# A change to a kernel

A Trainium2 kernel in Tile. Each change is traced through the code before it is run; then its result is given, and at the end why.

## The inputs

From the reference program:

~~~python
D_MODEL = 1024
BATCH = 1
SEQ = 512
DEPTH = 2
N_MEM = 256
BLOCK_Q = 128
MIX_WIDTH = D_MODEL
MEM_WIDTH = D_MODEL // 4
MAIN_WIDTH = MIX_WIDTH - MEM_WIDTH
MEM_HEADS = 4
MEM_DIM = MEM_WIDTH // MEM_HEADS
MLA_V = 64
MLA_HEADS = MAIN_WIDTH // MLA_V
MLA_NOPE = 64
MLA_ROPE = 32
MLA_QK = MLA_NOPE + MLA_ROPE
Q_LORA = 384
KV_LORA = 256
ROPE_THETA = 10000.0
MAX_POS_OFFSET = 4096
FOX_DIM = 64
FOX_HEADS = MAIN_WIDTH // FOX_DIM
EPS = 1e-6
N_A = (DEPTH + 1) // 2
N_B = DEPTH // 2
A_IN = Q_LORA + KV_LORA + MLA_ROPE + MEM_WIDTH + MIX_WIDTH
B_IN = 3 * MAIN_WIDTH + FOX_HEADS + MEM_WIDTH + MIX_WIDTH
CHUNK = 64
HGRN_BLOCK = 16
SB_BLOCK = 128
N_EVEN = (DEPTH + 1) // 2
N_ODD = DEPTH // 2
A_HEADS = 4
A_DK = 128
A_DV = 128
A_QK = A_HEADS * A_DK
A_V = A_HEADS * A_DV
B_HEADS = 4
B_HD = 128
B_WIDTH = B_HEADS * B_HD
P_EVEN = 2 * A_QK + 2 * A_V + 3 * B_WIDTH
MIX_EVEN = A_V + B_WIDTH
C_HEADS = 8
C_DQK = 64
C_DV = 128
C_QK = C_HEADS * C_DQK
C_V = C_HEADS * C_DV
def setup_inputs(seed=0):
    out = dict(first_inputs(seed))
    for name, value in second_inputs(seed + 1).items():
        if name != "x":
            out[name + "_2"] = value
    return out
def setup_inputs(seed=0):
    import zlib
    import numpy as np
    out = dict(_drawn_inputs(seed))
    spreads = {}
    factors = {'norm_pre': 2.839,
     'norm_post': 4.898,
     'mem_norm': 8.0,
     'q_norm_a': 6.825,
     'kv_norm_a': 4.431,
     'ada_b_2': 2.892,
     'norm_mix_g_2': 8.0,
     'norm_ffn_g_2': 8.0,
     'hgrn_norm_g_2': 8.0,
     'odd_conv_b_2': 64.0,
     'odd_norm_g_2': 64.0,
     'ffn_conv_b_2': 21.402,
     'final_g_2': 8.195,
     'odd_conv_w_2': 5.505}
    for name, (base, spread) in spreads.items():
        noise = np.random.default_rng([zlib.crc32(name.encode()), seed]).standard_normal(out[name].shape)
        drawn = base * np.exp(spread * noise) if base else spread * noise
        out[name] = jnp.asarray(drawn.astype(out[name].dtype))
    for name, factor in factors.items():
        out[name] = (out[name] * factor).astype(out[name].dtype)
    return out
~~~

## The kernel

This version passes the check below. Parts that the changes do not touch are left out, as marked.

~~~python
from contextlib import ExitStack
import numpy as np
import concourse.bass as bass
import concourse.tile as tile
from concourse import mybir
F32 = mybir.dt.float32
F32R = mybir.dt.float32r
BF16 = mybir.dt.bfloat16
I32 = mybir.dt.int32
U8 = mybir.dt.uint8
AF = mybir.ActivationFunctionType
ALU = mybir.AluOpType
AX = mybir.AxisListType
PSUM = bass.MemoryType.PSUM
S = 512
D = 1024
KT = D // 128
# ... lines 18 to 22 left out
FULL = slice(0, S)
HALVES = (slice(0, 256), slice(256, 512))
# ... lines 25 to 27 left out
def _cols(w, idx):
    idx = np.asarray(idx)
    out = np.zeros((w.shape[0], len(idx)), w.dtype)
# ... lines 31 to 37 stand in the diff
    if by_token:
        n = UNIT // c
        return [(k, min(k + n, kt), 0, c) for k in range(0, kt, n)]
    return [(0, kt, a, a + 128) for a in range(0, c, 128)]
# ... lines 42 to 46 left out
def _r(a, b):
    return list(range(a, b))
# ... lines 49 to 52 left out
def _plan_qup():
    out = []
    for j in range(6):
        c = []
        for h in (2 * j, 2 * j + 1):
            b = 96 * h
            nope = _r(b, b + 64)
            rope = _r(b + 64, b + 96) + _r(b + 80, b + 96) + _r(b + 64, b + 80)
            c += nope + rope if h % 2 == 0 else rope + nope
        out.append(c)
    return out
def _plan_kup():
    return [_r(256 * j, 256 * j + 64) + _r(256 * j + 128, 256 * j + 192) for j in range(6)]
# ... lines 66 to 73 stand in the diff
    out = []
    for p in range(2):
        out.append(_r(1024 + 256 * p, 1280 + 256 * p))
        out.append(_r(1536 + 256 * p, 1792 + 256 * p))
        for h in (2 * p, 2 * p + 1):
            out.append(_r(512 + 128 * h, 640 + 128 * h) + _r(128 * h, 128 * h + 128))
    for p in range(2):
        out.append(_r(3072 + 256 * p, 3328 + 256 * p))
        for h in (2 * p, 2 * p + 1):
# ... lines 83 to 91 stand in the diff
def _plan_ffn_in():
    return [_r(128 * j, 128 * j + 128) + _r(2816 + 128 * j, 2944 + 128 * j) for j in range(22)]
FFN_GROUPS = [(0, 8), (8, 15), (15, 22)]
SQ4 = [_r(256 * i, 256 * i + 256) for i in range(4)]
# ... lines 96 to 98 left out
def _vecs(i):
# ... lines 100 to 117 left out
    for g in range(4):
        bf[32 * g:32 * g + 12, 0] = i["b_f"][0]
    add("b_f", bf)
    add("lb", _vec(i["hgrn_lb_2"][0]))
    add("hgrn_g", _vec(i["hgrn_norm_g_2"][0]))
    for t in range(4):
        add(f"ocw{t}", _vec(i["odd_conv_w_2"][0, t]))
# ... lines 125 to 131 stand in the diff
    add("c", _vec(i["c_2"][0]))
    return np.ascontiguousarray(np.concatenate(parts, 1))
def _consts():
    p = np.arange(128)[:, None]
# ... lines 136 to 142 stand in the diff
    inv = (np.float32(10000.0) ** (-np.arange(16, dtype=np.float32) / np.float32(16))).astype(np.float32)
    cosr = np.stack([np.tile(inv, 2), np.full(32, np.pi / 2)], 1)
    sinr = np.stack([np.concatenate([-inv, inv]), np.zeros(32)], 1)
    e = np.concatenate([cosr, sinr, cosr, sinr])
    k = np.concatenate([cosr, cosr, sinr, sinr])
    rope = np.concatenate([e, k], 1).astype(np.float32)
    rope = np.concatenate([rope, rope[:, [1, 3]] / np.float32(2 * np.pi)], 1).astype(np.float32)
    hot = np.zeros((128, 12), np.float32)
# ... lines 151 to 159 stand in the diff
    f = lambda n: np.asarray(i[n])
    a = {}
    a["xT"] = np.ascontiguousarray(f("x")[0].T.reshape(KT, 128, S).transpose(1, 0, 2))
# ... lines 163 to 165 left out
    a["c32"], a["masks"], a["lev"] = _consts()
    def put(name, w, plan, tok=()):
        a[name] = np.concatenate([_chunk(_cols(w, c), n in tok) for n, c in enumerate(plan)])
    for l in range(2):
        put(f"w_mem{l}", f("w_mem_kv")[l], [_r(0, 256), _r(256, 512)], (1,))
        put(f"w_out{l}", f("w_out")[l], SQ4)
    put("w_in0", f("w_in_a")[0], _plan_in0())
# ... lines 173 to 182 stand in the diff
        w = f("ffn_w_out_2")[l]
        a[f"w_fout{l}"] = np.concatenate(
            [_chunk(w[128 * g0:128 * g1, 256 * n:256 * n + 256]) for g0, g1 in FFN_GROUPS for n in range(4)])
# ... lines 186 to 190 left out
class _Emit:
# ... lines 192 to 194 left out
        self.cst = P("cst", 1)
        self.wst = P("wst", 2)
        self.whl = P("whl", 4)
# ... lines 198 to 200 left out
        self.vp = P("vp", 2)
        self.adap = P("adap", 1)
        self.tmp = P("tmp", 4)
        self.sm = P("sm", 4)
        self.fillers, self.late, self.soon = [], 1000, 300
        self.set_name, self.set_uses, self.early = None, [], {}
        self.ps_acc = P("ps_acc", 2, space=PSUM)
        self.ps_sc = P("ps_sc", 2, space=PSUM)
        self.ps_tr = P("ps_tr", 2, space=PSUM)
        self.ps_o = P("ps_o", 2, space=PSUM)
    def q(self, dt=F32):
        return self.quad.tile([128, 4, S], dt, name="quad", tag="quad")
# ... lines 213 to 217 left out
    def p2(self, dt=F32):
        return self.ph.tile([128, S], dt, name="ph", tag="ph")
    def h(self, dt=F32):
        return self.hd.tile([128, S], dt, name="hd", tag="hd")
# ... lines 222 to 228 stand in the diff
        o, n = VOFF[name]
        return self.vecs[:, o:o + n] if k is None else self.vecs[:, o + k:o + k + 1]
    def fill(self, n=1):
# ... lines 232 to 249 left out
    def split(self, src, out):
        hi, lo = out
        self.nc.scalar.copy(hi, src)
        self.nc.vector.tensor_tensor(lo, src, hi.bitcast(F32), op=ALU.subtract)
        return hi, lo
    def weights(self, name, off, kt, c, by_token=False, spare=False):
        nc = self.nc
        if (name, off) in self.early:
            return self.early.pop((name, off))
        units = _units(kt, c, by_token)
        got = {}
        def load(u):
            k0, k1, c0, c1 = units[u]
            kn, cn = k1 - k0, c1 - c0
            o = off + sum(128 * (b - a) * (e - d) for a, b, d, e in units[:u])
            view = lambda t: t[:, :kn * cn].rearrange("p (k c) -> p k c", c=cn)
            st = self.wst.tile([128, UNIT], F32, name="wst", tag="wst")
            d = self.ap[name]
            nc.sync.dma_start(st[:, :kn * cn], bass.AP(tensor=d.tensor, offset=d.offset + o,
# ... lines 269 to 275 stand in the diff
            nc.scalar.copy(hi[:, :kn * cn], st[:, :kn * cn])
            nc.vector.tensor_tensor(lo[:, :kn * cn], st[:, :kn * cn], hi[:, :kn * cn].bitcast(F32), op=ALU.subtract)
            return view(hi), view(lo)
        def get(k, c0, n):
            for u, (k0, k1, a, b) in enumerate(units):
                if k0 <= k < k1 and a <= c0 < b:
                    if u not in got:
                        got[u] = load(u)
                    hi, lo = got[u]
                    return hi[:, k - k0, c0 - a:c0 - a + n], lo[:, k - k0, c0 - a:c0 - a + n]
        return get, c
    def prefetch(self, *ws):
        for name, off, kt, c, by_token in ws:
# ... lines 289 to 297 left out
    def chunks(self, name, plan, kt):
        off = 0
# ... lines 300 to 303 left out
    def tile_t(self, ps, get, c0, X, sp=FULL, first=0):
        kt = len(X)
# ... lines 306 to 309 left out
    def tile_n(self, ps, get, c, X, i):
        kt = len(X)
# ... lines 312 to 315 left out
    def gemm_t(self, w, X, evac, n=S):
        get, c = w
        for i in range(c // 128):
            ps = self.acc()
            self.tile_t(ps[:, :n], get, 128 * i, X, slice(0, n))
            evac(i, ps[:, :n])
    def gemm_n(self, w, X, evac, nt=4):
        get, c = w
        for i in range(nt):
            ps = self.acc()
            self.tile_n(ps[:, :c], get, c, X, i)
            evac(i, ps[:, :c])
    def gemm_first(self, X, n, ts):
        tiles = []
        for u, ((get, c), evac) in enumerate(ts):
            for i in range(2):
                if n is None and u == 0:
                    ps = self.acc()
                else:
                    ps = self.ps_sc.tile([128, S], F32, name="sc", tag="sc")
                tiles.append((ps, get, i, evac))
        for h, sp in enumerate(HALVES):
            if n is not None:
                (get, c), evac = n
                for i in (2 * h, 2 * h + 1):
                    ps = self.acc()
                    self.tile_n(ps[:, :c], get, c, X, i)
                    evac(i, ps[:, :c])
            for ps, get, i, evac in tiles:
# ... lines 345 to 355 stand in the diff
        for i in ws:
            ws[i](0, 0, 128)
        self.prefetch(*nxt.first)
        ps = {i: self.acc() if n % 4 < 2 else self.ps_sc.tile([128, S], F32, name="sc", tag="sc") for n, i in enumerate(ws)}
        for sp in HALVES:
            for i in ws:
                self.tile_t(ps[i][:, sp], ws[i], 0, X, sp)
                with self.tc.high_priority(offset=self.soon):
                    evac(i, ps[i][:, sp], sp)
            run(sp)
    def sumsq(self, pe=False):
        return _SumSq(self, pe)
    def rstd(self, ss, dim, out=None):
# ... lines 369 to 372 left out
        self.nc.gpsimd.tensor_tensor(r, v, self.mhalf[:, :n], op=ALU.pow)
        return r
    def rows(self, cols):
        n = cols.shape[1]
        d = self.tm()[:, :128 * n]
        self.nc.vector.scalar_tensor_tensor(d.rearrange("p (i t) -> p i t", t=128),
                                            self.ident[:, None, :].to_broadcast([128, n, 128]), -1.0,
                                            cols[:, :, None].to_broadcast([128, n, 128]), op0=ALU.mult, op1=ALU.mult)
# ... lines 381 to 386 stand in the diff
        nc.vector.tensor_reduce(nm, ps[:, :n], axis=AX.X, op=ALU.max, negate=True)
        P = self.tmp.tile([128, S], F32, name="P", tag="tmp")[:, :n]
        sm = self.s(1)
        self.act(P, ps[:, :n], AF.Exp, bias=nm, accum_out=sm)
        rs = self.s(1)
        nc.vector.reciprocal(rs, sm)
        if tt in NORM_ACT:
            nc.scalar.activation(P, P, AF.Copy, scale=rs)
        else:
            nc.vector.tensor_scalar(P, P, rs, None, op0=ALU.mult)
        tr = self.ps_tr.tile([128, S], F32, name="tr", tag="tr")
# ... lines 398 to 411 left out
            ps = self.ps_sc.tile([128, S], F32, name="sc", tag="sc")
# ... lines 413 to 429 left out
        Y[j] = self.split(gate, next(self.ynew))
    def mem_attention(self, l, qm, gates, Y):
        nc = self.nc
        for j in range(2):
            PTs = []
            for e in range(2):
# ... lines 436 to 438 left out
                    ps = self.ps_sc.tile([128, S], F32, name="sc", tag="sc")
# ... lines 440 to 442 left out
                PTs.append(PT)
            po = self.pv_pair(PTs, [self.vm[l][:, m, 128 * j:128 * j + 128] for m in range(2)], 2, causal=False)
            self.gated(po, gates[6 + j], Y, 6 + j)
    def setup(self):
        nc, cst, ap = self.nc, self.cst, self.ap
        nv = ap["vecs"].shape[1]
        self.vecs = cst.tile([128, nv], F32, name="vecs")
        nc.scalar.dma_start(self.vecs, ap["vecs"])
        c32 = cst.tile([128, ap["c32"].shape[1]], F32, name="c32")
# ... lines 452 to 462 stand in the diff
    def load_x(self):
        self.x = self.cst.tile([128, KT, S], F32, name="x")
        for k in range(0, KT, 2):
# ... lines 466 to 483 stand in the diff
        p = self.ap["pos"]
        nc.scalar.dma_start(pi_, bass.AP(tensor=p.tensor, offset=p.offset, ap=[[0, 128], [1, S]]))
        pf = self.tm()
# ... lines 487 to 490 left out
        c2 = float(np.float32(np.floor((two_pi - c1) * 2 ** 21) / 2 ** 21))
        c3 = float(np.float32(two_pi - c1 - c2))
# ... lines 493 to 509 left out
    def mem_kv(self):
# ... lines 511 to 516 left out
        M = []
        mh, ml = (self.q(F32R).rearrange("p q t -> p (q t)").rearrange("p (k t) -> p k t", t=n) for _ in range(2))
        for k in range(KT):
            hi, lo = mh[:, k], ml[:, k]
# ... lines 521 to 525 left out
        self.M = M
# ... lines 527 to 529 left out
    def mem_layer(self, l):
# ... lines 531 to 537 left out
        def ev_v(i, ps):
            nc.scalar.activation(vm[:, i], ps, AF.Copy, scale=self.rmT[:, i:i + 1])
        self.gemm_t(self.weights(f"w_mem{l}", 0, KT, 256), self.M, ev_k, n=256)
        self.gemm_n(self.weights(f"w_mem{l}", KT * 128 * 256, KT, 256, True), self.M, ev_v, nt=2)
    def modulations(self):
# ... lines 543 to 546 left out
        for l in range(2):
            m = self.cst.tile([128, 48], F32, name=f"mod{l}")
            self.mod.append(m)
            for g in range(6):
                acc = [None]
                for k in range(0, KT, 2):
                    self.fillers.append(lambda l=l, g=g, k=k, acc=acc: self.ada(l, g, k, acc))
    def ada(self, l, g, k0, acc):
        nc = self.nc
        d = self.ap[f"w_ada{l}"]
        if k0 == 0:
            acc[0] = self.adap.tile([128, 1024], F32, name="ada_acc", tag="ada_acc")
        for k in (k0, k0 + 1):
            c = self.cs[:, k:k + 1]
            for u in range(2):
                st = self.adap.tile([128, 512], F32, name="ada_st", tag="ada_st", bufs=2)
                nc.sync.dma_start(st, bass.AP(tensor=d.tensor, offset=d.offset + (16 * g + 2 * k + u) * 128 * 512,
                                              ap=[[512, 128], [1, 512]]))
                a = acc[0][:, 512 * u:512 * u + 512]
# ... lines 566 to 569 left out
        if k0 < KT - 2:
            return
        ps = self.ada_ps
# ... lines 573 to 579 stand in the diff
            t = ps[:, 256 + 128 * u:384 + 128 * u]
            nc.tensor.transpose(t, e[:, 128 * u:128 * u + 128], self.ident)
            at = slice(8 * g + u, 8 * g + 8, 2)
            nc.vector.tensor_tensor(m[:, at], b[:, at], t[:, 0:128:32], op=ALU.subtract)
    def pre_norm(self, l):
        n = _PreNorm(self, l)
        for k in range(KT):
            n.add(k, FULL)
        n.run(FULL)
        return n.X, n.rT
    def scaled(self, scale=1.0):
        def ev(ps):
# ... lines 592 to 595 left out
    def gates(self, name, offs, X):
        G = [self.q(), self.q()]
        G = [G[k // 4][:, k % 4] for k in range(KT)]
        for n, o in enumerate(offs):
            def ev(i, ps):
                g = G[2 * n + i]
                self.nc.vector.tensor_tensor(g, ps, self.r, op=ALU.mult)
                self.act(g, g, AF.Silu)
            self.gemm_t(self.weights(name, o, KT, 256), X, ev)
            self.fill(2)
        return G
    def out_first(self, l, Y, nxt):
        nc = self.nc
        ss = self.sumsq()
        R = [t.rearrange("p a b -> p (a b)") for t in (self.vp.tile([128, 2, 768], F32, name="V", tag="V") for _ in range(2))]
        R = [R[k // 3][:, S * (k % 3):S * (k % 3) + S] for k in range(6)] + [self.h() for _ in range(2)]
        def ev(i, ps, sp):
# ... lines 613 to 631 left out
        nc.vector.tensor_tensor(f, ss, rT, op=ALU.mult)
        nc.vector.tensor_tensor(f, f, rT, op=ALU.mult)
        f = self.rstd(f, dim)
        nc.vector.scalar_tensor_tensor(f, f, scale, rT, op0=ALU.mult, op1=ALU.mult)
        return f
    def block_a(self, nxt):
        nc = self.nc
        X, rT = self.pre_norm(0)
# ... lines 640 to 642 left out
        offs = [o for o, _ in self.chunks("w_in0", _plan_in0(), KT)]
        W = lambda i: self.weights("w_in0", offs[i], KT, 256)
        new = self.pairs()
        CQ, CK = [], []
        ssq, ssk = self.sumsq(), self.sumsq()
        def low(dst, ss, gain):
            def ev(ps):
                g = self.v(gain, len(dst))
                hi, lo = next(new)
# ... lines 652 to 656 left out
        evq, evk = low(CQ, ssq, "q_norm"), low(CK, ssk, "kv_norm")
# ... lines 658 to 677 left out
        qm = []
        evm = self.scaled(0.125)
# ... lines 680 to 684 left out
        G = self.gates("w_in0", offs[4:], X)
        V = self.values()
        for g, (o, c) in enumerate(self.chunks("w_vup", _plan_vup(), 2)):
            def ev_v(i, ps):
                nc.scalar.activation(V[i][:, 384 * g:384 * g + 384], ps, AF.Copy, scale=fkT[:, i:i + 1])
            self.gemm_n(self.weights("w_vup", o, 2, c, True), CK, ev_v)
        Y, self.ynew = [None] * KT, self.pairs()
# ... lines 692 to 711 left out
    def values(self):
        t = [self.vp.tile([128, 2, 768], F32, name="V", tag="V") for _ in range(2)]
        return [t[i // 2][:, i % 2] for i in range(4)]
    def log_sigmoid(self, z, out):
        nc = self.nc
        nc.scalar.activation(out, z, AF.Abs)
        self.act(out, out, AF.Exp, scale=-1.0)
        self.act(out, out, AF.Ln, bias=self.one[:out.shape[0]] if out.shape[0] == 128 else 1.0)
        nc.vector.scalar_tensor_tensor(out, z, 0.0, out, op0=ALU.min, op1=ALU.subtract)
    def block_b(self, pre, nxt):
        nc = self.nc
# ... lines 723 to 763 stand in the diff
                nc.vector.tensor_scalar(lf, LF.bitcast(F32), self.hot[:, 2 * j + e:2 * j + e + 1], None, op0=ALU.mult)
                r = slice(64 * e, 64 * e + 64)
                PTs.append(self.causal_scores(QK[0][r], QK[1][r], (lf, RF)))
            po = self.pv_pair(PTs, [V[s][:, 128 * j:128 * j + 128] for s in range(4)], 4)
            self.gated(po, G[j], Y, j)
            self.fill(2)
        self.out_first(1, Y, nxt)
    def residual(self, l, which, name, base, Y, kt, nxt=None):
        b = 16 if which == "mix" else 40
        def ev(k, ps, sp=FULL):
            self.nc.vector.scalar_tensor_tensor(self.x[:, k, sp], ps, self.mod[l][:, b + k:b + k + 1],
                                                self.x[:, k, sp], op0=ALU.mult, op1=ALU.add)
            if nxt is not None:
                nxt.add(k, sp)
        if nxt is None:
# ... lines 779 to 785 stand in the diff
        ss = self.s(4)
        junk = self.tm()
        i = 0
        for ps in ps_list:
# ... lines 790 to 797 left out
        nc.gpsimd.tensor_tensor(c, ss, self.mhalf, op=ALU.pow)
        if rd is not None:
            nc.vector.tensor_tensor(c, c, rd, op=ALU.mult)
        on = self.tm().rearrange("p (i d) -> p i d", d=128)
        i = 0
        for ps in ps_list:
# ... lines 804 to 807 left out
        tr = self.ps_tr.tile([128, S], F32, name="tr", tag="tr")
# ... lines 809 to 811 left out
    def even(self, pre, nxt):
# ... lines 813 to 822 left out
        X = pre.X
        plan = _plan_even()
        offs = [o for o, _ in self.chunks("w_even", plan, KT)]
        W = lambda i: self.weights("w_even", offs[i], KT, 256, i in (0, 4, 8, 11))
        Y, self.ynew = [None] * KT, self.pairs()
        for p in range(2):
            V = self.vp.tile([128, 2, 768], F32, name="V", tag="V").rearrange("p a b -> p (a b)")
            V = V[:, :1024].rearrange("p (a b) -> p a b", b=256)
            G = []
# ... lines 832 to 835 left out
            ev_v = lambda i, ps: nc.scalar.copy(V[:, i], ps)
# ... lines 837 to 841 left out
            for u in range(2):
# ... lines 843 to 846 left out
                def ev(i, ps):
# ... lines 848 to 857 left out
        for p in range(2):
            V = self.vp.tile([128, 2, 768], F32, name="V", tag="V").rearrange("p a b -> p (a b)")
            V = V[:, :1024].rearrange("p (a b) -> p a b", b=256)
            self.gemm_n(W(8 + 3 * p), X, lambda i, ps: nc.scalar.copy(V[:, i], ps))
            for u in range(2):
                h = 2 * p + u
                q, k = (self.h() for _ in range(2))
                def ev(i, ps):
# ... lines 866 to 872 left out
    def hgrn_head(self, h, St, q, qf, k, f, V, gate, Y):
        nc = self.nc
        Sd, So = St[:, :512].rearrange("p (j t) -> p j t", t=128), St[:, 512:1280]
        nc.gpsimd.memset(Sd, 0.0)
        tot = f
        for l in range(-1, 9):
            a = q if l < 0 else qf
            if l >= 1:
# ... lines 881 to 883 left out
                kv = k.rearrange("p (b two m) -> p b two m", two=2, m=m)
                tv = tot.rearrange("p (b two) -> p b two", two=2)
                nc.vector.tensor_tensor(qv[:, :, 1], qv[:, :, 1], tv[:, :, 0:1].to_broadcast([128, nb, m]), op=ALU.mult)
                nc.vector.tensor_tensor(kv[:, :, 0], kv[:, :, 0], tv[:, :, 1:2].to_broadcast([128, nb, m]), op=ALU.mult)
                if l < 8:
                    nt = self.tm()[:, :nb]
                    nc.vector.tensor_tensor(nt, tv[:, :, 0], tv[:, :, 1], op=ALU.mult)
                    tot = nt
            ps = self.ps_sc.tile([128, S], F32, name="sc", tag="sc")
            if l < 0:
# ... lines 894 to 900 stand in the diff
                right = lambda v: v.rearrange("p (b two w) -> p b two w", two=2, w=w)[:, :, 1]
                for j in range(4):
                    t = slice(128 * j, 128 * j + 128)
# ... lines 904 to 910 stand in the diff
                    nc.tensor.matmul(ps[:, 128 * u:128 * u + 128], k[:, 128 * j:128 * j + 128],
                                     a[:, 128 * j + 128:128 * j + 256], start=True, stop=True)
                nc.scalar.copy(So[:, 0:128], ps[:, 0:128])
                nc.scalar.copy(So[:, 640:768], ps[:, 128:256])
            else:
# ... lines 916 to 918 left out
                nc.scalar.copy(So[:, 128:640], ps)
        off = {0: 0, 1: 384, 2: 640}
# ... lines 921 to 925 left out
        tr = self.head_norm([po], None)
        yt = self.tm()
        nc.vector.scalar_tensor_tensor(yt, tr, self.v("hgrn_g", h), gate, op0=ALU.mult, op1=ALU.mult)
        Y[h] = self.split(yt, next(self.ynew))
    def stick_head(self, h, q, k, V, Y):
        nc = self.nc
        L = self.q()
        A = self.q()
        po = self.ps_o.tile([128, S], F32, name="po", tag="o")
        for j in reversed(range(4)):
# ... lines 936 to 953 stand in the diff
        yt = self.tm()
        nc.scalar.copy(yt, po)
        Y[4 + h] = self.split(yt, next(self.ynew))
    def odd(self, pre, nxt):
        nc = self.nc
# ... lines 959 to 973 stand in the diff
            nc.scalar.activation(l[g], z[g], AF.Abs)
            self.act(l[g], l[g], AF.Exp, scale=-1.0)
            self.act(l[g], l[g], AF.Ln, bias=self.one[g])
            nc.vector.scalar_tensor_tensor(l[g], z[g], 0.0, l[g], op0=ALU.min, op1=ALU.subtract)
# ... lines 978 to 985 stand in the diff
                    nc.tensor.matmul(pc[:, u, t], w[g, 128 * t:128 * t + 128], self.ident[g, g], start=True, stop=True)
            nc.vector.tensor_copy(aT, pc[:, 0])
            self.act(en, pc[:, 1], AF.Exp, scale=-1.0)
        Y, self.ynew = [None] * KT, self.pairs()
        for p in range(4):
            V = self.vp.tile([128, 2, 768], F32, name="V", tag="V").rearrange("p a b -> p (a b)")
# ... lines 992 to 998 stand in the diff
                self.act(o, ps, AF.Sigmoid)
                O.append(o)
            def ev_qk(i, ps):
                c = p + 4 * i
                y = self.h()
                nc.scalar.activation(y, ps, AF.Identity, bias=self.v("ocb", c), scale=self.v("ocw3", c))
                for s in range(1, 4):
                    nc.vector.scalar_tensor_tensor(y[:, s:], ps[:, :S - s], self.v(f"ocw{3 - s}", c), y[:, s:],
                                                   op0=ALU.mult, op1=ALU.add)
# ... lines 1008 to 1028 stand in the diff
        Wt = self.q()
        for j in range(4):
            t0 = 128 * j
            d = slice(t0, t0 + 128)
            ps = self.ps_sc.tile([128, S], F32, name="sc", tag="sc")
            nc.tensor.matmul(ps[:, t0:], k[:, d], q[:, t0:], start=True, stop=True)
            self.act(Wt[:, j, d], E[:, d], AF.Exp, bias=aT[:, j, h:h + 1])
            if j < 3:
                self.act(Wt[:, j, t0 + 128:], pm[:, t0 + 128:], AF.Exp, bias=aT[:, j, h:h + 1])
# ... lines 1038 to 1041 left out
            po = self.ps_sc.tile([128, 2, 129], F32, name="sc", tag="sc")
# ... lines 1043 to 1051 left out
        tr = self.head_norm(pieces, None, rd)
        yt = self.tm()
        nc.vector.scalar_tensor_tensor(yt, tr, self.v("odd_g", h), og, op0=ALU.mult, op1=ALU.mult)
        Y[h] = self.split(yt, next(self.ynew))
    def ffn(self, l, pre, nxt):
        nc = self.nc
        X = pre.X
        base = 0
        def pair(j, U, new):
            y = self.tm()
            def ev(i, ps):
# ... lines 1063 to 1072 left out
        for g0, g1 in FFN_GROUPS:
# ... lines 1074 to 1076 left out
            for j in range(g0 + 2 if g0 == 0 else g0, g1):
                w, ev = pair(j, U, new)
                self.gemm_t(w, X, ev)
                self.fill(2)
            base = self.residual(l, "ffn", f"w_fout{l}", base, U, g1 - g0, nxt if g1 == 22 else None)
class _SumSq:
    def __init__(self, e, pe=False):
        self.e, self.pe, self.acc, self.seen, self.last, self.ps = e, pe, None, {}, {}, {}
    def add(self, src, sp=FULL):
# ... lines 1086 to 1094 left out
        if self.acc is None:
            self.acc = e.tmp.tile([128, S], F32, name="ssacc", tag="ssacc", bufs=1)
# ... lines 1097 to 1108 left out
    def columns(self, sp):
        return self.e.ps_tr.tile([128, S], F32, name="tr", tag="tr")[:, :(sp.stop - sp.start) // 128]
# ... lines 1111 to 1119 left out
        ps = self.columns(sp)
# ... lines 1121 to 1125 left out
class _Next:
    late = False
    def __init__(self, e, name="", plan=(), first=()):
        self.e, self.X, self.new, self.ss, self.pe = e, [], e.pairs(), None, False
        offs = [o for o, _ in e.chunks(name, plan, KT)]
        self.first = [(name, offs[i], KT, len(plan[i]), t) for i, t in first]
# ... lines 1132 to 1141 left out
class _PreNorm(_Next):
    late = True
    def __init__(self, e, l, *first):
        super().__init__(e, *first)
        self.l, self.rT = l, None
    def add(self, k, sp):
        e, nc, g = self.e, self.e.nc, self.e.v(f"norm_pre{self.l}", k)
        hi, lo = self.operand(k)
        x = e.x[:, k, sp]
        nc.scalar.activation(hi[:, sp], x, AF.Copy, scale=g)
        nc.vector.scalar_tensor_tensor(lo[:, sp], x, g, hi[:, sp].bitcast(F32), op0=ALU.mult, op1=ALU.subtract)
    def run(self, sp):
        e = self.e
        for k in range(KT):
            self.square(k, sp)
        if self.rT is None:
            e.r = e.p2()
            self.rT = e.cst.tile([128, 4], F32, name=f"rT{self.l}")
        r = e.rstd(self.ss.total(sp), D, self.rT[:, sp.start // 128:sp.stop // 128])
        e.nc.scalar.copy(e.r[:, sp], e.rows(r))
class _Modulated(_Next):
    def __init__(self, e, l, which, *first):
        super().__init__(e, *first)
        self.l, self.which, self.G = l, which, None
    def run(self, sp):
        e, nc = self.e, self.e.nc
        b = 0 if self.which == "mix" else 24
        mod, n = e.mod[self.l], sp.stop - sp.start
        if self.G is None:
            self.G = e.s(8)
            nc.vector.scalar_tensor_tensor(self.G, mod[:, b + 8:b + 16], 1.0, e.v(f"{self.which}_g{self.l}"),
                                           op0=ALU.add, op1=ALU.mult)
        r = e.rows(e.rstd(self.ss.total(sp), D))
        for k in range(KT):
            hi, lo = self.operand(k)
            shift = mod[:, b + k:b + k + 1]
            u = e.tm()[:, :n]
            nc.vector.scalar_tensor_tensor(u, e.x[:, k, sp], self.G[:, k:k + 1], r, op0=ALU.mult, op1=ALU.mult)
            nc.scalar.activation(hi[:, sp], u, AF.Identity, bias=shift)
            nc.vector.scalar_tensor_tensor(lo[:, sp], u, shift, hi[:, sp].bitcast(F32), op0=ALU.add, op1=ALU.subtract)
class _Final(_Next):
    def run(self, sp):
        e, n = self.e, sp.stop - sp.start
        r = e.rows(e.rstd(self.ss.total(sp), D))
        for k in range(KT):
            y = e.tm()[:, :n]
            e.nc.vector.scalar_tensor_tensor(y, e.x[:, k, sp], e.v("final_g", k), r, op0=ALU.mult, op1=ALU.mult)
            e.nc.sync.dma_start(e.ap["out"][:, k, sp], y)
def _emit(ctx, tc, ap, stop=None):
    e = _Emit(ctx, tc, ap)
    e.setup()
    e.mem_kv()
    e.mem_layer(0)
# ... lines 1195 to 1205 stand in the diff
              ("xf1", lambda: e.ffn(1, ffn1, _Final(e)))]
    for name, f in stages:
        f()
# ... lines 1209 to 1227 left out
~~~

## The check

Each version is built for the chip and then run in the instruction-level simulator with its race detector on. The run must end, and the outputs must be finite and agree with the reference within bounds. A version can fail by a data race, a semaphore race, a deadlock, NaN or inf, wrong values, a read of memory that it has not written, or a refusal by the build. The simulator fills memory that was never written with NaN and refuses most reads of bytes that still belong to an earlier tile. Tile gives a tile its slot at its first write; tiles of one tag take their slots in the order in which the code first writes them, while other ready work may be reordered; a deadlock over slots is found when the kernel is built. The race detector takes semaphore waits and drains, with what follows from them, as order. Queue order serves between TensorE's matmuls and transposes, except in the row-tile case below; on another engine it does not order a compute instruction's write after an earlier compute instruction's read, whatever the distance. It also counts as data races, when nothing orders them, two engines on one PSUM bank and 32-partition quadrant, reads included; two matmuls from different row tiles of one tiling mode into one bank and quadrant; and two Pool instructions in which different Q7 cores both read or both write the same 16 partitions, the cores being counted from each operand's start partition. A wait on an engine's compute instruction covers its earlier compute instructions. Most reads of SBUF or PSUM bytes last written under another tensor's name are refused, padding included.

## Change 1, to the kernel above

~~~diff
--- before.py
+++ after.py
@@ -31,7 +31,7 @@
     at = idx >= 0
     out[:, at] = w[:, idx[at]]
     return out
-UNIT = 1024
+UNIT = 1088
 def _units(kt, c, by_token):
     if kt * c <= UNIT:
         return [(0, kt, 0, c)]
@@ -66,8 +66,8 @@
 def _plan_vup():
     return [sum([_r(128 * h + 64, 128 * h + 128) for h in range(6 * g, 6 * g + 6)], []) for g in range(2)]
 def _plan_in1():
-    f = (_r(2304, 2316) + [-1] * 20) * 4
-    out = [f] + [_r(1536 + 256 * i, 1792 + 256 * i) for i in range(3)]
+    out = [_r(1536 + 256 * i, 1792 + 256 * i) for i in range(3)]
+    out[2] += _r(2304, 2316)
     out += [_r(2316, 2572)] + [_r(2572 + 256 * i, 2828 + 256 * i) for i in range(4)]
     return out + [_r(128 * j, 128 * j + 128) + _r(768 + 128 * j, 896 + 128 * j) for j in range(6)]
 def _plan_even():
@@ -83,9 +83,9 @@
             out.append(_r(2048 + 128 * h, 2176 + 128 * h) + _r(2560 + 128 * h, 2688 + 128 * h))
     return out
 def _plan_odd():
-    out = [_r(3072, 3080) + [-1] * 24 + _r(3080, 3088) + [-1] * 88]
+    out = []
     for p in range(4):
-        out.append(_r(1024 + 256 * p, 1280 + 256 * p))
+        out.append(_r(1024 + 256 * p, 1280 + 256 * p) + (_r(3072, 3088) if p == 0 else []))
         out.append(_r(2048 + 256 * p, 2304 + 256 * p))
         out.append(_r(128 * p, 128 * p + 128) + _r(512 + 128 * p, 640 + 128 * p))
     return out
@@ -125,7 +125,7 @@
     add("ocb", _vec(i["odd_conv_b_2"][0]))
     gb = np.zeros((128, 1), f32)
     gb[0:8, 0] = i["odd_gate_b_2"][0, :8]
-    gb[32:40, 0] = i["odd_gate_b_2"][0, 8:]
+    gb[64:72, 0] = i["odd_gate_b_2"][0, 8:]
     add("gate_b", gb)
     add("odd_g", _vec(i["odd_norm_g_2"][0]))
     add("final_g", _vec(i["final_g_2"]))
@@ -136,7 +136,6 @@
     f = np.arange(128)[None, :]
     ident = (p == f).astype(np.float32)
     negincl = -(p >= f).astype(np.float32)
-    strict = (p < f).astype(np.float32)
     mask_st = np.where(p <= f, 0.0, NEG).astype(np.float32)
     mask_ts = np.where(f <= p, 0.0, NEG).astype(np.float32)
     mask_strict = np.where(p < f, 0.0, NEG).astype(np.float32)
@@ -151,9 +150,9 @@
     for g in range(4):
         hot[32 * g + np.arange(12), np.arange(12)] = 1.0
     c32 = np.concatenate([ident, negincl, rope, hot], 1).astype(np.float32)
-    masks = np.stack([strict, mask_st, mask_ts, mask_strict], 1).astype(np.float32)
+    masks = np.stack([mask_st, mask_ts, mask_strict], 1).astype(np.float32)
     x = p ^ f
-    lev = [(p == f)] + [(p < f) & (x >= 2 ** l) & (x < 2 ** (l + 1)) for l in range(7)]
+    lev = [(p < f) & (x >= 2 ** l) & (x < 2 ** (l + 1)) for l in range(7)] + [p == f]
     lev = np.stack(lev, 1).astype(np.float32)
     return np.ascontiguousarray(c32), np.ascontiguousarray(masks), np.ascontiguousarray(lev)
 def _pack(i):
@@ -173,10 +172,10 @@
     put("w_qup", f("w_q_up_a")[0], _plan_qup())
     put("w_kup", f("w_kv_up_a")[0], _plan_kup())
     put("w_vup", f("w_kv_up_a")[0], _plan_vup(), (0, 1))
-    put("w_in1", f("w_in_b")[0], _plan_in1(), (1, 2, 3))
+    put("w_in1", f("w_in_b")[0], _plan_in1(), (0, 1, 2))
     put("w_even", f("even_w_in_2")[0], _plan_even(), (0, 4, 8, 11))
     put("w_even_out", f("even_w_out_2")[0], SQ4)
-    put("w_odd", f("odd_w_in_2")[0], _plan_odd(), (1, 4, 7, 10))
+    put("w_odd", f("odd_w_in_2")[0], _plan_odd(), (0, 3, 6, 9))
     put("w_odd_out", f("odd_w_out_2")[0], SQ4)
     for l in range(2):
         put(f"w_fin{l}", f("ffn_w_in_2")[l], _plan_ffn_in())
@@ -222,7 +221,7 @@
     def tm(self, dt=F32):
         return self.tmp.tile([128, S], dt, name="tmp", tag="tmp")
     def s(self, n):
-        return self.sm.tile([128, n], F32, name="sm", tag=f"sm{n}")
+        return self.sm.tile([128, n], F32, name="sm", tag=f"sm{n}", bufs=4 if n <= 4 else 1)
     def acc(self):
         return self.ps_acc.tile([128, S], F32, name="acc", tag="acc")
     def v(self, name, k=None):
@@ -269,7 +268,7 @@
                                                        ap=[[kn * cn, 128], [1, kn * cn]]))
             if spare:
                 t = self.q(F32R).rearrange("p a b -> p (a b)")
-                hi, lo = t[:, :UNIT], t[:, UNIT:]
+                hi, lo = t[:, :1024], t[:, 1024:]
             else:
                 hi = self.whl.tile([128, UNIT], F32R, name="whi", tag="whi")
                 lo = self.whl.tile([128, UNIT], F32R, name="wlo", tag="wlo")
@@ -345,11 +344,13 @@
                 self.tile_t(ps[:, sp], get, 128 * i, X, sp)
         for ps, get, i, evac in tiles:
             evac(i, ps)
-    def gemm_last(self, name, off, kt, X, evac, nxt, run, first=0):
+    def gemm_last(self, name, off, kt, X, evac, nxt, run, first=0, heads_sc=False):
         W = lambda i, spare=False: self.weights(name, off + i * kt * 128 * 128, kt, 128, spare=spare)[0]
         last = 3
+        third = (self.ps_o, "o") if heads_sc else (self.ps_sc, "sc")
         for i in range(KT - last):
-            ps = self.acc() if i % 4 < 2 else self.ps_sc.tile([128, S], F32, name="sc", tag="sc")
+            pool, tag = (self.ps_acc, "acc") if i % 4 < 2 else third
+            ps = pool.tile([128, S], F32, name=tag, tag=tag)
             self.tile_t(ps, W(i), 0, X, first=first)
             evac(i, ps, FULL)
         ws = {i: W(i, True) for i in range(KT - last, KT)}
@@ -381,6 +382,11 @@
         ps = self.ps_tr.tile([128, S], F32, name="tr", tag="tr")[:, :128 * n]
         self.nc.tensor.matmul(ps, self.negones, d, start=True, stop=True)
         return ps
+    def rows_of(self, t):
+        ps = self.ps_tr.tile([128, S], F32, name="tr", tag="tr")
+        for i in range(4):
+            self.nc.tensor.transpose(ps[:, 128 * i:128 * i + 128], t[:, i], self.ident)
+        return ps
     def softmax_pt(self, PT, tt, ps, n):
         nc = self.nc
         nm = self.s(1)
@@ -452,11 +458,11 @@
         nc.scalar.dma_start(c32, ap["c32"])
         self.ident, self.negincl = c32[:, :128], c32[:, 128:256]
         self.rope_c, self.hot = c32[:, 256:262], c32[:, 262:274]
-        self.negones = cst.tile([128, 128], F32, name="negones")
-        nc.vector.memset(self.negones, -1.0)
-        self.one = cst.tile([128, 1], F32, name="one")
+        fixed = cst.tile([128, 8], F32, name="fixed")
+        negone, self.one, self.mhalf = fixed[:, 0:1], fixed[:, 1:2], fixed[:, 4:8]
+        nc.vector.memset(negone, -1.0)
+        self.negones = negone.to_broadcast([128, 128])
         nc.vector.memset(self.one, 1.0)
-        self.mhalf = cst.tile([128, 4], F32, name="mhalf")
         nc.vector.memset(self.mhalf, -0.5)
         self.mod = []
         self.km, self.vm = [], []
@@ -466,18 +472,18 @@
             self.nc.sync.dma_start(self.x[:, k:k + 2], self.ap["xT"][:, k:k + 2])
     def masks(self):
         nc, cst, ap = self.nc, self.cst, self.ap
-        self.lev = cst.tile([128, 8, 128], U8, name="lev")
+        self.lev = cst.tile([128, 7, 128], U8, name="lev")
         for i in range(2):
             lv = self.tm().rearrange("p (l t) -> p l t", t=128)
             nc.scalar.dma_start(lv, ap["lev"][:, 4 * i:4 * i + 4])
-            nc.vector.tensor_copy(self.lev[:, 4 * i:4 * i + 4], lv)
-        self.identb = cst.tile([128, 128], BF16, name="identb")
-        nc.vector.tensor_copy(self.identb, self.ident)
+            n = 4 if i == 0 else 3
+            nc.vector.tensor_copy(self.lev[:, 4 * i:4 * i + n], lv[:, :n])
+        self.identb = self.ident.bitcast(BF16).rearrange("p (t two) -> p t two", two=2)[:, :, 1]
         mk = self.tm()
-        nc.scalar.dma_start(mk, ap["masks"].rearrange("p m t -> p (m t)"))
-        masks = cst.tile([128, 4, 128], BF16, name="masks")
-        nc.vector.tensor_copy(masks.rearrange("p m t -> p (m t)"), mk)
-        self.strict, self.mask_st, self.maskb, self.maskb_strict = (masks[:, i] for i in range(4))
+        nc.scalar.dma_start(mk[:, :384], ap["masks"].rearrange("p m t -> p (m t)"))
+        masks = cst.tile([128, 3, 128], BF16, name="masks")
+        nc.vector.tensor_copy(masks.rearrange("p m t -> p (m t)"), mk[:, :384])
+        self.mask_st, self.maskb, self.maskb_strict = (masks[:, i] for i in range(3))
     def rope_tables(self):
         nc = self.nc
         pi_ = self.tm(I32)
@@ -573,7 +579,7 @@
         for u in range(4):
             nc.tensor.matmul(ps[32 * u:32 * u + 32, :256], self.negones[:, :32], acc[0][:, 256 * u:256 * u + 256],
                              start=True, stop=True)
-        e = self.adap.tile([128, 256], F32, name="ada_e", tag="ada_e")
+        e = self.adap.tile([128, 512], F32, name="ada_st", tag="ada_st", bufs=2)[:, :256]
         nc.scalar.copy(e, ps[:, :256])
         b, m = self.v(f"ada_b{l}"), self.mod[l]
         for u in range(2):
@@ -723,41 +729,45 @@
         X = pre.X
         plan = _plan_in1()
         offs = [o for o, _ in self.chunks("w_in1", plan, KT)]
-        W = lambda i: self.weights("w_in1", offs[i], KT, len(plan[i]), i in (1, 2, 3))
+        W = lambda i: self.weights("w_in1", offs[i], KT, len(plan[i]), i < 3)
         V = self.values()
         def ev_v(g):
             def ev(i, ps):
-                nc.scalar.activation(V[i][:, 256 * g:256 * g + 256], ps, AF.Copy, scale=pre.rT[:, i:i + 1])
+                r = pre.rT[:, i:i + 1]
+                nc.scalar.activation(V[i][:, 256 * g:256 * g + 256], ps[:, :256], AF.Copy, scale=r)
+                if g == 2:
+                    nc.scalar.activation(f[:, i, :, 0:12], ps[:, None, 256:268].to_broadcast([128, 4, 12]), AF.Copy,
+                                         scale=r)
             return ev
         qm = []
         evm = self.scaled(0.125)
-        self.gemm_first(X, (W(1), ev_v(0)), [(W(4), lambda i, ps: qm.append(evm(ps)))])
-        self.gemm_n(W(2), X, ev_v(1))
-        self.gemm_n(W(3), X, ev_v(2))
+        self.gemm_first(X, (W(0), ev_v(0)), [(W(3), lambda i, ps: qm.append(evm(ps)))])
+        self.gemm_n(W(1), X, ev_v(1))
+        f = self.tm().rearrange("p (i g h) -> p i g h", g=4, h=32)
+        nc.vector.memset(f, 0.0)
+        self.gemm_n(W(2), X, ev_v(2))
         LF = self.p2(F32R)
         RF = self.p2(F32R)
-        def ev_f(i, ps):
-            z, l, F, o = self.tm(), self.tm(), self.tm(), self.tm()
-            nc.vector.tensor_tensor(z, ps, self.r, op=ALU.mult)
-            nc.vector.tensor_scalar(z, z, self.v("b_f"), None, op0=ALU.add)
-            self.log_sigmoid(z, l)
-            nc.vector.memset(o, 0.0)
-            nc.vector.tensor_tensor_scan(F, l, o, 0.0, op0=ALU.add, op1=ALU.add)
-            for dst, a in ((LF, 0), (RF, 64)):
-                nc.vector.memset(dst[64 - a:128 - a].bitcast(F32), -1.0 if a == 0 else 1.0)
-                hi = self.tm(F32R)
-                nc.vector.tensor_copy(hi[a:a + 64], F[a:a + 64])
-                nc.vector.tensor_copy(dst[a:a + 32], hi[a:a + 32].bitcast(F32))
-                nc.vector.tensor_tensor(dst[a + 32:a + 64], F[a + 32:a + 64], hi[a + 32:a + 64].bitcast(F32),
-                                        op=ALU.subtract)
-        self.gemm_t(W(0), X, ev_f)
-        G = self.gates("w_in1", offs[5:9], X)
+        ps = self.rows_of(f.rearrange("p i g h -> p i (g h)"))
+        z, l, F, o = self.tm(), self.tm(), self.tm(), self.tm()
+        nc.vector.tensor_scalar(z, ps, self.v("b_f"), None, op0=ALU.add)
+        self.log_sigmoid(z, l)
+        nc.vector.memset(o, 0.0)
+        nc.vector.tensor_tensor_scan(F, l, o, 0.0, op0=ALU.add, op1=ALU.add)
+        for dst, a in ((LF, 0), (RF, 64)):
+            nc.vector.memset(dst[64 - a:128 - a].bitcast(F32), -1.0 if a == 0 else 1.0)
+            hi = self.tm(F32R)
+            nc.vector.tensor_copy(hi[a:a + 64], F[a:a + 64])
+            nc.vector.tensor_copy(dst[a:a + 32], hi[a:a + 32].bitcast(F32))
+            nc.vector.tensor_tensor(dst[a + 32:a + 64], F[a + 32:a + 64], hi[a + 32:a + 64].bitcast(F32),
+                                    op=ALU.subtract)
+        G = self.gates("w_in1", offs[4:8], X)
         Y, self.ynew = [None] * KT, self.pairs()
         self.mem_attention(1, qm, G, Y)
         evk = self.scaled(1.0)
         for j in range(6):
             QK = []
-            self.gemm_t(W(9 + j), X, lambda i, ps: QK.append((evm if i == 0 else evk)(ps)))
+            self.gemm_t(W(8 + j), X, lambda i, ps: QK.append((evm if i == 0 else evk)(ps)))
             PTs = []
             for e in range(2):
                 lf = self.h(F32R)
@@ -779,7 +789,7 @@
             for k in range(KT):
                 self.gemm_t(self.weights(name, base + k * kt * 128 * 128, kt, 128), Y, lambda i, ps: ev(k, ps))
         else:
-            self.gemm_last(name, base, kt, Y, ev, nxt, nxt.run)
+            self.gemm_last(name, base, kt, Y, ev, nxt, nxt.run, heads_sc=name == "w_odd_out")
         return base + kt * 128 * 1024
     def head_norm(self, ps_list, cols, rd=None):
         nc = self.nc
@@ -894,7 +904,7 @@
                 for j in range(4):
                     t = slice(128 * j, 128 * j + 128)
                     nc.tensor.matmul(ps[:, t], k[:, t], a[:, t], start=True, stop=True)
-                nc.vector.copy_predicated(Sd, self.lev[:, 0:1].to_broadcast([128, 4, 128]),
+                nc.vector.copy_predicated(Sd, self.ident.bitcast(I32)[:, None].to_broadcast([128, 4, 128]),
                                           ps.rearrange("p (j t) -> p j t", t=128))
             elif l < 7:
                 w, n = 2 ** l, 64 // 2 ** l
@@ -904,7 +914,7 @@
                     nc.tensor.matmul(ps[:, 64 * j:64 * j + 64], k[:, t], right(a[:, t]), start=True, stop=True)
                 nc.vector.copy_predicated(
                     Sd.rearrange("p j (b two w) -> p j b two w", two=2, w=w)[:, :, :, 1],
-                    right(self.lev[:, l + 1])[:, None].to_broadcast([128, 4, n, w]),
+                    right(self.lev[:, l])[:, None].to_broadcast([128, 4, n, w]),
                     ps[:, :256].rearrange("p (j b w) -> p j b w", j=4, w=w))
             elif l == 7:
                 for u, j in ((0, 0), (1, 2)):
@@ -936,18 +946,17 @@
             a = 128 * j
             d = slice(a, a + 128)
             ps = self.ps_sc.tile([128, S], F32, name="sc", tag="sc")
-            nc.tensor.matmul(ps[:, a:], k[:, d], q[:, a:], start=True, stop=True)
+            nc.tensor.matmul(ps[:, a:], k[:, d], q[:, a:], start=True, stop=False)
+            nc.tensor.matmul(ps[:, d], self.identb, self.maskb_strict, start=False, stop=True)
             e = self.tm()
             nc.scalar.activation(e[:, a:], ps[:, a:], AF.Abs)
             self.act(e[:, a:], e[:, a:], AF.Exp, scale=-1.0)
             self.act(e[:, a:], e[:, a:], AF.Ln, bias=self.one)
             nc.vector.scalar_tensor_tensor(L[:, j, a:], ps[:, a:], 0.0, e[:, a:], op0=ALU.max, op1=ALU.add)
-            nc.vector.tensor_tensor(L[:, j, d], L[:, j, d], self.strict, op=ALU.mult)
             for m in range(3, j, -1):
                 nc.tensor.matmul(ps[:, 128 * m:], self.negones, L[:, m, 128 * m:], start=False, stop=False,
                                  skip_group_check=True)
-            nc.tensor.matmul(ps[:, a:], self.negincl, L[:, j, a:], start=False, stop=False, skip_group_check=True)
-            nc.tensor.matmul(ps[:, d], self.identb, self.maskb_strict, start=False, stop=True, skip_group_check=True)
+            nc.tensor.matmul(ps[:, a:], self.negincl, L[:, j, a:], start=False, stop=True, skip_group_check=True)
             self.act(A[:, j, a:], ps[:, a:], AF.Exp)
         for j in range(4):
             nc.tensor.matmul(po[:, 128 * j:], V[:, j], A[:, j, 128 * j:], start=j == 0, stop=j == 3)
@@ -959,15 +968,16 @@
         X = pre.X
         plan = _plan_odd()
         offs = [o for o, _ in self.chunks("w_odd", plan, KT)]
-        W = lambda i: self.weights("w_odd", offs[i], KT, len(plan[i]), i in (1, 4, 7, 10))
-        g = slice(32, 40)
+        W = lambda i: self.weights("w_odd", offs[i], KT, len(plan[i]), i % 3 == 0)
+        g, gl = slice(64, 72), slice(96, 104)
         a = self.p2()
-        M = self.p2()
-        aT = self.cst.tile([128, 4, 8], F32, name="aT")
-        en = self.cst.tile([128, 4, 8], F32, name="en")
-        nhot = self.cst.tile([128, 8], F32, name="nhot")
+        M = self.p2(F32R)
+        t = self.adap.tile([128, 1024], F32, name="ada_acc", tag="ada_acc")
+        aT, en = (t[:, 32 * u:32 * u + 32].rearrange("p (t h) -> p t h", h=8) for u in range(2))
+        nhot = self.cst.tile([128, 8], F32R, name="nhot")
         nc.vector.tensor_scalar(nhot, self.hot[:, 0:8], -1.0, None, op0=ALU.mult)
-        def ev_gate(i, ps):
+        def gates(t):
+            ps = self.rows_of(t)
             z, l, F, o, ig = (self.tm() for _ in range(5))
             nc.vector.tensor_scalar(z[g], ps[g], self.v("gate_b")[g], None, op0=ALU.add)
             nc.scalar.activation(ig[g], ps[0:8], AF.Identity, bias=self.v("gate_b")[0:8])
@@ -978,8 +988,11 @@
             nc.vector.memset(o[g], 0.0)
             nc.vector.tensor_tensor_scan(F[g], l[g], o[g], 0.0, op0=ALU.add, op1=ALU.add)
             nc.vector.tensor_tensor(a[g], ig[g], F[g], op=ALU.subtract)
-            nc.vector.tensor_tensor_scan(M[g], o[g], a[g], 0.0, op0=ALU.add, op1=ALU.max)
-            nc.vector.tensor_tensor(F[g], F[g], M[g], op=ALU.add)
+            nc.vector.memset(M[64:128].bitcast(F32), 0.0)
+            nc.vector.tensor_tensor_scan(l[g], o[g], a[g], 0.0, op0=ALU.add, op1=ALU.max)
+            nc.vector.tensor_copy(M[g], l[g])
+            nc.vector.tensor_tensor(M[gl], l[g], M[g].bitcast(F32), op=ALU.subtract)
+            nc.vector.tensor_tensor(F[g], F[g], l[g], op=ALU.add)
             pc = self.ps_o.tile([128, 2, 4, 8], F32, name="pc", tag="o")
             for t in range(4):
                 for u, w in ((0, a), (1, F)):
@@ -992,7 +1005,10 @@
             V = V[:, :1032].rearrange("p (a u b) -> p a u b", u=2, b=129)
             nc.vector.memset(V[:, :, :, 128:129], 1.0)
             def ev_v(i, ps):
-                nc.scalar.copy(V[:, i, :, :128], ps.rearrange("p (u d) -> p u d", d=128))
+                nc.scalar.copy(V[:, i, :, :128], ps[:, :256].rearrange("p (u d) -> p u d", d=128))
+                if p == 0:
+                    nc.scalar.copy(gt[:, i, 0:8], ps[:, 256:264])
+                    nc.scalar.copy(gt[:, i, 64:72], ps[:, 264:272])
             O, QK = [], []
             def ev_o(i, ps):
                 o = self.p2()
@@ -1008,21 +1024,23 @@
                 self.act(y, y, AF.Silu)
                 QK.append(y)
             if p == 0:
-                self.gemm_first(X, (W(1), ev_v), [(W(2), ev_o)])
-                self.gemm_t(W(0), X, ev_gate)
+                gt = self.tm().rearrange("p (i c) -> p i c", c=128)
+                nc.vector.memset(gt, 0.0)
+                self.gemm_first(X, (W(0), ev_v), [(W(1), ev_o)])
+                gates(gt)
             else:
-                self.gemm_n(W(1 + 3 * p), X, ev_v)
-                self.gemm_t(W(2 + 3 * p), X, ev_o)
-            self.gemm_t(W(3 + 3 * p), X, ev_qk)
+                self.gemm_n(W(3 * p), X, ev_v)
+                self.gemm_t(W(1 + 3 * p), X, ev_o)
+            self.gemm_t(W(2 + 3 * p), X, ev_qk)
             for u in range(2):
                 self.mlstm_head(2 * p + u, QK[0][64 * u:64 * u + 64], QK[1][64 * u:64 * u + 64], V[:, :, u], O[u],
                                 a, M, aT, en, nhot, Y)
         self.residual(1, "mix", "w_odd_out", 0, Y, KT, nxt)
     def mlstm_head(self, h, q, k, V, og, a, M, aT, en, nhot, Y):
         nc = self.nc
-        g = slice(32, 40)
+        g = slice(64, 128)
         pm = self.ps_tr.tile([128, S], F32, name="tr", tag="tr")
-        nc.tensor.matmul(pm, nhot[g, h:h + 1].to_broadcast([8, 128]), M[g], start=True, stop=True)
+        nc.tensor.matmul(pm, nhot[g, h:h + 1].to_broadcast([64, 128]), M[g], start=True, stop=True)
         E = self.tm()
         nc.vector.tensor_tensor(E.rearrange("p (j t) -> p j t", t=128), pm.rearrange("p (j t) -> p j t", t=128),
                                 self.mask_st[:, None, :].to_broadcast([128, 4, 128]), op=ALU.add)
@@ -1195,11 +1213,11 @@
     e.load_x()
     e.mem_layer(1)
     start = ((0, False), (1, False))
-    b = _PreNorm(e, 1, "w_in1", _plan_in1(), ((1, True), (4, False)))
+    b = _PreNorm(e, 1, "w_in1", _plan_in1(), ((0, True), (3, False)))
     mix0 = _Modulated(e, 0, "mix", "w_even", _plan_even(), ((0, True), (1, False)))
     mix0.pe = True
     ffn0 = _Modulated(e, 0, "ffn", "w_fin0", _plan_ffn_in(), start)
-    mix1 = _Modulated(e, 1, "mix", "w_odd", _plan_odd(), ((1, True), (2, False)))
+    mix1 = _Modulated(e, 1, "mix", "w_odd", _plan_odd(), ((0, True), (1, False)))
     ffn1 = _Modulated(e, 1, "ffn", "w_fin1", _plan_ffn_in(), start)
     stages = [("h0", lambda: e.block_a(b)), ("h1", lambda: e.block_b(b, mix0)), ("xm0", lambda: e.even(mix0, ffn0)),
               ("xf0", lambda: e.ffn(0, ffn0, mix1)), ("xm1", lambda: e.odd(mix1, ffn1)),
~~~

### Trace

1. The hunks in order.
- `UNIT` 1024 to 1088: staging and whi/wlo tiles, unit split.
- `_plan_in1`: 12 forget columns join chunk 2 (268 wide); indices shift by one.
- `_plan_odd`: 16 gate columns join chunk 0 (272 wide).
- `gate_b` forget bias moves to partitions 64:72.
- `_consts`: `strict` dropped, 3 masks, `lev` reordered with the diagonal last.
- `put` token sets: (0,1,2) and (0,3,6,9).
- `s(n)`: bufs 1 for n > 4.
- Spare weights: halves at 1024.
- `gemm_last`: `heads_sc` picks pool `ps_o`, tag "o".
- `rows_of`: four transposes into a "tr" tile.
- `setup`: tile `fixed`; `negones` becomes a broadcast column.
- `masks`: `lev` of 7 levels; `identb` becomes a strided bf16 view of `ident`.
- `ada`: `e` takes tag "ada_st".
- `block_b`: `f` tile, `rows_of`, new indices.
- `residual`: passes `heads_sc`.
- `hgrn_head`: predicates `ident.bitcast(I32)` and `lev[:, l]`.
- `stick_head`: mask matmul moved forward, multiply by `strict` removed.
- `odd`: g = 64:72, gl = 96:104, `M` and `nhot` F32R, `aT`/`en` in "ada_acc", `gt` tile.
- `mlstm_head`: contraction over 64:128.
- `_emit`: prefetch indices.

2. Units. `n = UNIT // c`: c=256 gives 4 (1024 elements), c=268 gives 4 (1072), c=272 gives 4 (1088, an exact fit), c=384 gives 2. No plain chunk has kt*c between 1025 and 1088: kt·128 is 1024 or 896, kt·256 is 1792 or 2048. Spare weights have c=128 and kt ≤ 8, so at most 1024 fits each half of the 2048-wide quad. Growth per partition: 10 slots × 256 B = 2560 B. Savings: negones about 500, identb 256, masks 256, lev 128, ada_e 1024, aT/en 256, sm8 slots. Net growth is small; the total cannot be formed.

3. Indices. `_plan_in1` now reads V 0–2, qm 3, gates 4–7, QK 8–13, which matches `W(3)`, `offs[4:8]`, `W(8 + j)` and prefetch `((0, True), (3, False))`. `_plan_odd` is 3 chunks per p, token chunks at `i % 3 == 0`, equal to (0,3,6,9). A 272-column fp32 output fits one bank.

4. `block_b`. `f` is memset whole before `gemm_n(W(2), ...)`; the closure reads it only for g == 2. Per token tile i, columns 0:12 are copied to four groups of 32, scaled by `pre.rT[:, i]`. After transposing, partition 32g+h holds head h, the old layout that `b_f` and `hot` expect. Is tag "tmp" (4 slots) enough? `f` releases after the transposes. z, l live together, z ends in `log_sigmoid`, then o, F, and each `hi`: at most 4 live.

5. Constants. Is column 1 of each bf16 pair the right half? 1.0f is 0x3F800000, whose high half 0x3F80 is bf16 1.0; the offset of 2 bytes is element-aligned, as the Trainium skill's "SBUF — State Buffer" requires. The bytes stay under tile `c32`, written by the setup DMA. `negones` has step 0 over `fixed[:, 0:1]`, written by its memset; columns 2:4 are never named. It serves as the stationary operand of fp32 matmuls, like the `nhot[...].to_broadcast` form. `lev`: trip 0 copies levels 0–3, trip 1 copies 4–6, so `lev[:, l]` is level l. The I32 predicate is nonzero on the diagonal only; the Trainium skill does not say whether the predicate width is restricted.

6. `stick_head`. j=3: a=384, scores to `ps[:, 384:]` with start, the mask adds NEG where p ≥ f. For masked entries Abs is large, Exp(-x) is 0, Ln(1) is 0 and max(x, 0) is 0, so L = 0, the same as the removed multiply. Later matmuls accumulate on set bits. j=0: the mask covers 0:128 of a fully written bank. The value of NEG is left out; `mask_st` adds use it finitely. The reads of `ps` carry Tile's dependencies before the next matmul.

7. Slot reuse. `e` in "ada_st" (2 slots) comes after the last `st` of the group, whose readers precede it; no cycle. `t` in "ada_acc" (1 slot) is first written in `gates`. A filler `ada` that ran during `odd` would need that slot. `s(8)` is `G` of `_Modulated`, finished within each `gemm_last` before the next norm. In `gemm_last` only i = 2, 3 use "o": two tiles, two slots.

8. `odd`, tmp slots. `gt` lives through `gemm_first`; the printed `ev_v` and `ev_o` take no tmp tile. In `gates`, `gt` releases after the transposes. z and ig take slots, l the third, z ends, o and F follow: ig, l, o, F are 4 live. Partitions 0:8 hold input gates and 64:72 forget gates, matching `gate_b`.

9. `M`. `memset(M[64:128])` covers every partition that `mlstm_head` reads. `M[g]` gets the rounded hi part, and `M[gl]` the remainder. `hot` has ones at rows 64+h and 96+h for column h, so the matmul sums hi and lo. Rows 72–75 have ones only in columns 8–11, outside `hot[:, 0:8]`. In `tensor_tensor(M[gl], l[g], M[g]...)` both inputs start at partition 64, which meets the rule in "VectorE: DVE Perf Modes" on SBUF inputs. The output starts at 96, a quadrant start. `nhot[g]` and `M[g]` both start at 64 with K=64, and both are F32R.

10. The `pc` bank. The matmuls `w[g, ...]` with `ident[g, g]` now sit at row 64 and all share one row tile. `tensor_copy(aT, pc[:, 0])` and `act(en, pc[:, 1])` read one bank from two engines, and Tile serializes same-bank pairs within a tensor. New: `aT` and `en` are columns 0:32 and 32:64 of one tile, disjoint, each written before `mlstm_head` reads it.

11. Row tiles in `mlstm_head`. `pm` now comes from a 64-row tile at 64. Scores for u=0 use rows 0:64 and u=1 rows 64:128, in "sc" banks; `pm` is in a "tr" bank, a separate live tile. Could `pm` reuse a bank after another row tile? The earlier "tr" users are full-array matmuls, or an earlier `pm` at the same row, and the slot is handed over after its readers finish.

12. `rows_of`. Four fp32 transposes fill all 512 columns of one bank from fully memset sources. In `gates`, `ps[g]` on VectorE and `ps[0:8]` on ScalarE touch different quadrants. In `ev_v`, every read of `ps` is on ScalarE.

13. Weighing. No printed line gives a certain fault. What remains possible, in order of meeting: a build refusal of the strided bf16 `identb`, the broadcast `negones` or the I32 predicate, or SBUF space; then a slot deadlock on "ada_acc". The riskiest new access is `M[g]` over 64:128 in `mlstm_head`, closed by `nc.vector.memset(M[64:128].bitcast(F32), 0.0)`. The forecast is a pass.

Verdict before the run: it passes the check (chance of passing: 62 in 100).

### Result

The version passed the check.

## Why change 1 passed

A near version deadlocked:

~~~text
DeadlockException: Deadlock detected!
Tile V_12516 (needed by I-12517, InstMemset from kernel.py::1005) is waiting for a slot of tag 'V' (without tag= or offset=, a tile's tag is its name) of pool 'vp' (bufs=2); all of that tag's slots are held by V_11658, V_12122.
Tile tmp_11884 (needed by I-11895, InstTensorScalarPtr from kernel.py::988) is waiting for a slot of tag 'tmp' (without tag= or offset=, a tile's tag is its name) of pool 'tmp' (bufs=4); all of that tag's slots are held by tmp_11882, tmp_11883, tmp_11885, tmp_11886.
[cut]
~~~

From that version to this one (the hunks that bear on the fault; 4 others are left out):

~~~diff
--- before.py
+++ after.py
@@ -989,8 +990,8 @@
             nc.vector.tensor_tensor(a[g], ig[g], F[g], op=ALU.subtract)
             nc.vector.memset(M[64:128].bitcast(F32), 0.0)
-            nc.vector.tensor_tensor_scan(z[g], o[g], a[g], 0.0, op0=ALU.add, op1=ALU.max)
-            nc.vector.tensor_copy(M[g], z[g])
-            nc.vector.tensor_tensor(M[gl], z[g], M[g].bitcast(F32), op=ALU.subtract)
-            nc.vector.tensor_tensor(F[g], F[g], z[g], op=ALU.add)
+            nc.vector.tensor_tensor_scan(l[g], o[g], a[g], 0.0, op0=ALU.add, op1=ALU.max)
+            nc.vector.tensor_copy(M[g], l[g])
+            nc.vector.tensor_tensor(M[gl], l[g], M[g].bitcast(F32), op=ALU.subtract)
+            nc.vector.tensor_tensor(F[g], F[g], l[g], op=ALU.add)
             pc = self.ps_o.tile([128, 2, 4, 8], F32, name="pc", tag="o")
             for t in range(4):
~~~

The tightest place is tag "tmp" (4 slots, `P("tmp", 4)`) in `gates`, which names five tiles: `z, l, F, o, ig = (self.tm() for _ in range(5))`. The rule comes from Tile's slot handling and the message: a tile takes its slot at its first write and holds it until its last access.

In the passing version the last access of `z` is `scalar_tensor_tensor(l[g], z[g], 0.0, l[g], op0=ALU.min, ...)`. The first writes run z, ig, l, o, F. When F is written, ig, l and o are live and F takes the slot z freed, so 4 are held. The line that keeps this is `tensor_tensor_scan(l[g], o[g], a[g], ...)`: it reuses `l`, whose value the F scan has already consumed.

The near version wrote that scan into `z[g]`, so z lived past it. The scan needs `a`, `a` needs F, and F needs a fifth slot. The message matches: tmp_11884, third of the ids 11882 to 11886 and so likely F, waits while tmp_11882, tmp_11883, tmp_11885 and tmp_11886 (likely z, l, o, ig) hold all four. The wait of V_12516 is likely a consequence, since the heads that read the held V tiles need `M` and `aT` from `gates`.

The original kernel wrote this scan into `M[g]`, a `p2` tile, so z ended early there too.

The trace in hindsight. The forecast was right. Step 8 decided it: "z ends, o and F follow: ig, l, o, F are 4 live", against 4 slots, which is the count the near version broke. It did not name the scan into `l[g]` as the line that holds it, and step 13 ranked the `M[64:128]` read as riskiest instead. Step 2's list of kt*c values is not complete: `_plan_qup` chunks are 256 wide over 384 rows (3·256 = 768), and `_plan_kup` chunks give 2·128 = 256. Neither lies between 1025 and 1088, so its conclusion stands for the printed plans. Steps 2 (space), 5 (predicate width), 6 (NEG) and 7 (`s(8)` users) rested on left-out lines or unstated rules. The pass settles, for build and simulator: the strided `identb`, broadcast `negones`, I32 predicate, SBUF space and the "ada_acc" slot. None was run on the chip.

To carry over. When a change adds a scratch result to a block that names more tiles of one tag than the tag has slots, recount each tile from first write to last access. Reusing a tile that was already finished extends its life over the tiles of the tag first written in between; reuse one that still holds its slot when the last of them is first written and whose value is consumed before the reuse, or write into a tile of another tag that has room.
